# A change to a kernel

A Trainium2 kernel in raw Bass. Each change is traced through the code before it is run; then its result is given, and at the end why.

## The inputs

From the reference program:

~~~python
D_MODEL = 1024
BATCH = 1
SEQ = 512
DEPTH = 2
DEC_BATCH = 8
DEC_SEQ = 1
PAST_LEN = 4096
PAGE_SIZE = 128
N_MIXERS = 2
N_SSD_LAYERS = (DEPTH + N_MIXERS - 1) // N_MIXERS
N_SC_LAYERS = DEPTH // N_MIXERS
SSD_EXPAND = 2
D_INNER = SSD_EXPAND * D_MODEL
SSD_HEAD_DIM = 64
SSD_HEADS = D_INNER // SSD_HEAD_DIM
SSD_GROUPS = 4
D_STATE = 128
SSD_CONV_K = 4
SSD_CONV_DIM = D_INNER + 2 * SSD_GROUPS * D_STATE
SSD_IN_DIM = D_INNER + SSD_CONV_DIM + SSD_HEADS
CHUNK = 128
SC_EXPAND = 2
D_SC = SC_EXPAND * D_MODEL
SC_CONV_K = 3
SC_IN_DIM = 4 * D_SC
EPS = 1e-5
kernel_name = "ssd_shortconv_hybrid_step"
_drawn_inputs = setup_inputs
def setup_inputs(seed: int = 0) -> dict:
    key = jax.random.key(seed)
    ks = jax.random.split(key, 20)
    f32 = jnp.float32
    nrm = lambda k, s, sc: jax.random.normal(k, s, f32) * sc
    dt_init = jnp.exp(jax.random.uniform(ks[9], (N_SSD_LAYERS, SSD_HEADS), f32,
                                         minval=math.log(1e-3), maxval=math.log(1e-1)))
    return {
        "x_prompt": nrm(ks[0], (BATCH, SEQ, D_MODEL), 1.0),
        "x_sample": nrm(ks[1], (DEC_BATCH, DEC_SEQ, D_MODEL), 1.0),
        "state_ssm": nrm(ks[2], (N_SSD_LAYERS, DEC_BATCH, SSD_HEADS, SSD_HEAD_DIM, D_STATE), 0.3),
        "state_ssm_conv": nrm(ks[3], (N_SSD_LAYERS, DEC_BATCH, SSD_CONV_K - 1, SSD_CONV_DIM), 1.0),
        "state_sconv": nrm(ks[4], (N_SC_LAYERS, DEC_BATCH, SC_CONV_K - 1, D_SC), 1.0),
        "norm_w": 1.0 + nrm(ks[5], (DEPTH, D_MODEL), 0.02),
        "final_norm_w": 1.0 + nrm(ks[6], (D_MODEL,), 0.02),
        "ssd_w_in": nrm(ks[7], (N_SSD_LAYERS, D_MODEL, SSD_IN_DIM), D_MODEL ** -0.5),
        "ssd_conv_w": nrm(ks[8], (N_SSD_LAYERS, SSD_CONV_K, SSD_CONV_DIM), SSD_CONV_K ** -0.5),
        "ssd_conv_b": nrm(ks[10], (N_SSD_LAYERS, SSD_CONV_DIM), 0.02),
        "ssd_dt_bias": dt_init + jnp.log(-jnp.expm1(-dt_init)),
        "ssd_A_log": jnp.log(jax.random.uniform(ks[11], (N_SSD_LAYERS, SSD_HEADS), f32, minval=1.0, maxval=16.0)),
        "ssd_D": 1.0 + nrm(ks[12], (N_SSD_LAYERS, SSD_HEADS), 0.02),
        "ssd_norm_w": 1.0 + nrm(ks[13], (N_SSD_LAYERS, D_INNER), 0.02),
        "ssd_w_out": nrm(ks[14], (N_SSD_LAYERS, D_INNER, D_MODEL), D_INNER ** -0.5),
        "sc_w_in": nrm(ks[15], (N_SC_LAYERS, D_MODEL, SC_IN_DIM), D_MODEL ** -0.5),
        "sc_conv_w": nrm(ks[16], (N_SC_LAYERS, SC_CONV_K, D_SC), SC_CONV_K ** -0.5),
        "sc_w_out": nrm(ks[17], (N_SC_LAYERS, D_SC, D_MODEL), D_SC ** -0.5),
    }
def setup_inputs(seed=0):
    import zlib
    import numpy as np
    out = dict(_drawn_inputs(seed))
    spreads = {}
    factors = {}
    for name, (base, spread) in spreads.items():
        noise = np.random.default_rng([zlib.crc32(name.encode()), seed]).standard_normal(out[name].shape)
        drawn = base * np.exp(spread * noise) if base else spread * noise
        out[name] = __import__('jax').numpy.asarray(drawn.astype(out[name].dtype))
    for name, factor in factors.items():
        out[name] = (out[name] * factor).astype(out[name].dtype)
    return out
~~~

## The kernel

This version passes the check below. Parts that the changes do not touch are left out, as marked.

~~~python
from contextlib import ExitStack
import concourse.bass as bass
from concourse import mybir
F32 = mybir.dt.float32
F32R = mybir.dt.float32r
ALU = mybir.AluOpType
ACT = mybir.ActivationFunctionType
AX = mybir.AxisListType.X
ds = bass.ds
P = 128
D = 1024
SEQ = 512
NB = 8
T = SEQ + NB
TH = T // 2
KT = D // P
DI = 2048
HEADS, HD, GROUPS, NS = 32, 64, 4, 128
Q = 128
NC = SEQ // Q
XBC = DI + 2 * GROUPS * NS
TILES = DI // P
STEPS = TILES // GROUPS
# ... lines 24 to 26 left out
RAW, SLOT = 2, 4
LN_EXP, SILU = 6, 18
PRE0, PRE1 = TAPS0 - 1, TAPS1 - 1
COL0 = 512 - TH
# ... lines 31 to 39 left out
LAYER0 = [(g, what) for g, order in enumerate((FIRST, MIDDLE, MIDDLE, LAST, AFTER)) for what in order]
NUMBER = {chunk: n for n, chunk in enumerate(LAYER0)}
PASSES = range(GROUPS)
PAIR, USER = {}, {}
for _g, _what in LAYER0:
    for _part in range(2 if _what[0] in "ol" else 1):
        PAIR[_g, _what, _part] = (len(PAIR) % 2, len(PAIR) // 2)
        USER[PAIR[_g, _what, _part]] = (_g, _what, _part)
ADDED = {chunk: n for n, chunk in enumerate(c for c in PAIR if c[1][0] in "ol")}
def out_name(g, c):
    return f"l{c}" if (g, f"l{c}") in NUMBER else f"o{c}"
IN1 = len(LAYER0)
OUT1 = IN1 + 4 * TILES
CHUNKS = OUT1 + 16
def hybrid_step(nc, ins, outs):
    x_prompt, x_sample = ins["x_prompt"], ins["x_sample"]
    with ExitStack() as ctx:
        def sb(name, shape, dt=F32):
            return ctx.enter_context(nc.sbuf_tensor(name, shape, dt))
        def sem(name):
            return ctx.enter_context(nc.semaphore(name))
        pair = [ctx.enter_context(nc.psum_tensor(f"pair{i}", [P, 1024], F32)) for i in range(2)]
        bank = [pair[i // 2][:, i % 2 * 512:(i % 2 + 1) * 512] for i in range(4)]
        bank += [ctx.enter_context(nc.psum_tensor(f"bank{i}", [P, 512], F32)) for i in range(4, 8)]
        def half(p, hb):
            return pair[p][:, COL0 + hb * TH:COL0 + (hb + 1) * TH]
        def whole(p):
            return pair[p][:, COL0:COL0 + T]
        xT = sb("xT", [P, KT, T])
        hhi = sb("hhi", [P, KT, T], F32R)
        hlo = sb("hlo", [P, KT, T], F32R)
        raw = sb("raw", [P, RAW, 1024])
        whi = sb("whi", [P, SLOT, 1024], F32R)
        wlo = sb("wlo", [P, SLOT, 1024], F32R)
# ... lines 74 to 101 left out
        cst1 = sb("cst1", [P, TILES, NB, PRE1])
        tail0 = sb("tail0", [P, TAIL0, CT_TILES])
        dbc = sb("dbc", [P, HEADS])
        dch = sb("dch", [P, TILES])
# ... lines 106 to 111 left out
        dtch = sb("dtch", [P, TILES, NB])
        dcch = sb("dcch", [P, TILES, NB])
# ... lines 114 to 139 left out
        dwr = abc[:, 0, 0:KT * HEADS].rearrange("p (k h) -> p k h", h=HEADS)
        dws = yhf[:, 0:KT * 2 * HEADS].rearrange("p (k h) -> p k h", h=2 * HEADS)
# ... lines 142 to 145 left out
        tail1 = cst0[:, :, :, :].rearrange("p t b k -> p (t b k)")[:, 0:TAIL1 * TILES].rearrange("p (r t) -> p r t", t=TILES)
        dcf = dcch[:, :, :].rearrange("p t b -> p (t b)")
        def cw0(k, t):
            return colA[:, ds(k * CT_TILES + t, 1)]
        def cb0(t):
            return colA[:, ds(TAPS0 * CT_TILES + t, 1)]
        n0 = TAPS0 * CT_TILES + CT_TILES
        n1, nf, ng, c1 = 0, KT, 2 * KT, 2 * KT + TILES
# ... lines 154 to 157 left out
        w_in1 = ins["sc_w_in"][0].rearrange("(k p) n -> p k n", p=P)
        w_out1 = ins["sc_w_out"][0].rearrange("(k p) n -> p k n", p=P)
# ... lines 160 to 166 left out
        raw_in = [sem(f"raw_in{s}") for s in range(SLOT)]
        hi_done = sem("hi_done")
        lo_done = sem("lo_done")
# ... lines 170 to 200 left out
        stat_mm, rs_done, r2_done, xsum_done, ys_done = (sem(n) for n in ("stat_mm", "rs_done", "r2_done", "xsum_done", "ys_done"))
        yg_hi, yg_lo = sem("yg_hi"), sem("yg_lo")
        y_hi, y_lo = sem("y_hi"), sem("y_lo")
        res_done = sem("res_done")
        out_mm, out_evac, evac_a = sem("out_mm"), sem("out_evac"), sem("evac_a")
        u_done, cg_free, xin_free, z_free, bg_free = (sem(n) for n in ("u_done", "cg_free", "xin_free", "z_free", "bg_free"))
# ... lines 207 to 212 stand in the diff
            return row[:, SEQ:T]
        def y_tile(g, q):
            return ybuf[:, g % 2 * STEPS + q, :]
        def y_slot(r):
            r = r % TILES
            return (yhi[:, r, :], ylo[:, r, :]) if r < 4 else (hhi[:, (r - 4) % 8, :], hlo[:, (r - 4) % 8, :])
        def y_slot_free(eng, r):
            if r >= TILES:
                used = r - TILES if r % TILES < 4 or 8 <= r % TILES < 12 else r - 8
            elif r >= 12:
# ... lines 223 to 225 left out
            if r >= 4:
                eng.wait_ge(proj_done, OUT1 + used // 2 + 1)
# ... lines 228 to 230 left out
        def _(sp):
            def load(n, i, src):
                slot = i % RAW
                count = sp.snap(n + (1 + SLOT - RAW))
                sp.wait_ge(hi_done, count)
                sp.sem_inc(turnstile, 1)
                sp.wait_ge(lo_done, count)
                sp.sem_inc(turnstile, 1)
                k = src.shape[1]
                sp.dma_start(raw[:, slot, :].rearrange("p (k n) -> p k n", k=k), src).then_inc(raw_in[slot], 16)
            for t in range(4):
                sp.dma_start(x_nat[t], x_prompt[0, t * P:(t + 1) * P, :]).then_inc(x_in[t], 16)
            for n, (g, what) in enumerate(LAYER0):
                if n == 1:
                    sp.dma_start(dwr[:, :, :], w_in0[:, :, DI + XBC:DI + XBC + HEADS]).then_inc(dtw_in, 16)
                if what[0] in "ol":
                    c = int(what[1])
                    load(n, n, w_out0[:, (g - 1) * STEPS:g * STEPS, c * 256:(c + 1) * 256])
                else:
                    if what == "B":
                        col = 2 * DI + g * NS
                    elif what == "C":
                        col = 2 * DI + (GROUPS + g) * NS
                    else:
                        col = (g * STEPS + int(what[1])) * P + (DI if what[0] == "x" else 0)
                    load(n, n, w_in0[:, :, col:col + P])
            def load_out(base, w):
                with sp.Fori(0, 2) as half:
                    for c in range(8):
                        load(half * 8 + (base + c), c, w[:, 2 * c:2 * c + 2, ds(sp.snap(half * 512), 512)])
            with sp.Fori(0, TILES) as j:
                for m, part in enumerate((3, 1, 2, 0)):
                    load(j * 4 + (IN1 + m), m, w_in1[:, :, ds(sp.snap(j * P + part * DI), P)])
            load_out(OUT1, w_out1)
            sp.dma_start(outs["new_ssm_conv_s"][0, :, 0:PRE0 - 1, :], ins["state_ssm_conv"][0, :, 1:PRE0, :]).then_inc(direct_st, 16)
            sp.dma_start(outs["new_sconv_s"][0, :, 0:PRE1 - 1, :], ins["state_sconv"][0, :, 1:PRE1, :]).then_inc(direct_st, 16)
            sp.wait_ge(tail_c, 1)
            cp = outs["new_ssm_conv_p"][0, 0].rearrange("r (t c) -> (r t) c", c=P)
            csv = outs["new_ssm_conv_s"][0, :, PRE0 - 1, :].rearrange("b (t c) -> b t c", c=P)
            sp.dma_start(cp, tb0[0:72, 0, :]).then_inc(tail_st, 16)
            sp.dma_start(csv[0], tb0[72:96, 0, :]).then_inc(tail_st, 16)
            for b in range(1, NB):
                i, o = (b + 3) // 4, (b + 3) % 4 * CT_TILES
                sp.dma_start(csv[b], tb0[o:o + CT_TILES, i, :]).then_inc(tail_st, 16)
            sp.wait_ge(tail_c, 2)
            sp.dma_start(outs["new_sconv_p"][0, 0].rearrange("r (t c) -> (r t) c", c=P), tb1[0:32, 0, :]).then_inc(tail_st, 16)
            ssv = outs["new_sconv_s"][0, :, PRE1 - 1, :].rearrange("b (t c) -> b t c", c=P)
            for b in range(NB):
                i, o = (b + 2) // 5, (b + 2) % 5 * TILES
                sp.dma_start(ssv[b], tb1[o:o + TILES, i, :]).then_inc(tail_st, 16)
            for t in range(5):
                sp.wait_ge(fin_ev, t + 1)
                sp.wait_ge(evac_a, t + 1)
                if t < 4:
                    sp.dma_start(outs["y_prompt"][0, t * P:(t + 1) * P, :], x_nat[t]).then_inc(y_st, 16)
                else:
                    sp.dma_start(outs["y_sample"][:, 0, :], x_nat[4]).then_inc(y_st, 16)
            sp.wait_ge(y_st, 5 * 16)
            sp.wait_ge(tail_st, 18 * 16)
            sp.wait_ge(direct_st, 2 * 16)
        @block.gpsimd
        def _(pool):
# ... lines 293 to 295 left out
            pool.affine_select(out=ident[:, :], in_=ident[:, :], compare_op=ALU.not_equal, fill=1.0, base=0,
                               pattern=[[-1, P]], channel_multiplier=1).then_inc(consts, 1)
            pool.affine_select(out=mask[:, :], in_=mask[:, :], compare_op=ALU.is_ge, fill=0.0, base=0,
# ... lines 299 to 311 left out
            pool.sem_inc(lo_done, SLOT)
            pool.sem_inc(sqs_done, 1)
            def low(n, slot, turn):
                pool.wait_ge(hi_done, n + (1 + SLOT))
                pool.wait_ge(raw_in[slot % RAW], turn)
                pool.tensor_tensor(wlo[:, slot, :], raw[:, slot % RAW, :], whi[:, slot, :].bitcast(F32), ALU.subtract).then_inc(lo_done, 1)
            pool.wait_ge(xss_root, 1)
            pool.tensor_scalar(xs_norm, x_nat[4], ssq[0:NB, 4:5], None, ALU.mult).then_inc(xsn_done, 1)
            low(0, 0, 16)
            pool.wait_ge(dtw_hi, 1)
            pool.tensor_tensor(dws[:, :, HEADS:2 * HEADS], dwr[:, :, :], dws[:, :, 0:HEADS].bitcast(F32), ALU.subtract).then_inc(dtw_lo, 1)
            low(1, 1, 16)
            low(2, 2, 32)
            pool.wait_ge(xn_t, KT)
            pool.memset(sqs[:, :, :], 0.0).then_inc(sqs_zero, 1)
            def early_low():
                low(3, 3, 32)
            pool.wait_ge(sqs_zero, 1)
            def weigh(g, q):
# ... lines 331 to 338 left out
                scale = dte[:, :, g * 8 + 2 * q:g * 8 + 2 * q + 2].unsqueeze(3).broadcast_to([P, NC, 2, HD])
                pool.sem_inc(turnstile_p, 1)
                pool.tensor_tensor(xdd[:, :, :].rearrange("p c (h d) -> p c h d", h=2),
                                   xd[:, :, :].rearrange("p c (h d) -> p c h d", h=2), scale, ALU.mult).then_inc(xdd_done, 1)
# ... lines 343 to 357 left out
            def last_squares(g):
# ... lines 359 to 362 left out
                pool.sem_inc(turnstile_p, 1)
                pool.tensor_tensor(sqb[:, :], y_tile(g, 3), y_tile(g, 3), ALU.mult).then_inc(sqp_done, 1)
            def add_squares(g, q):
# ... lines 366 to 373 left out
                pool.sem_inc(turnstile_p, 1)
                pool.tensor_tensor(sqs[:, g, :], sqs[:, g, :], sqb[:, :], ALU.add).then_inc(sqs_done, 1)
# ... lines 376 to 393 left out
                weigh(g, 3)
                inject(g, 2)
            read_out(3, 2)
            add_squares(3, 1)
            inject(3, 3)
            read_out(3, 3)
# ... lines 400 to 405 stand in the diff
            act.sem_inc(fin_st, 16)
            for s in range(2):
                act.sem_inc(st_st[s], 16)
            act.sem_inc(ech_done, 1)
            act.sem_inc(bcd_out, 16)
            act.dma_start(x_nat[4], x_sample[:, 0, :]).then_inc(x_in[4], 16)
# ... lines 412 to 414 left out
            def logs(parts, n, factor=0):
                for dst, src in parts:
                    ln = act.activation(dst, src, ACT.Ln, scale=1.0 / n, bias=eps[0:dst.shape[0], factor:factor + 1])
                ln.then_inc(ln_done, 1)
            def roots(parts, done, count):
                act.wait_ge(ln_done, count)
                for dst, _ in parts:
                    ex = act.activation(dst, dst, ACT.Exp, scale=-0.5)
                ex.then_inc(done, 1)
            def group_parts(g):
                return (sqs[:, g, 0:TH], bank[6][:, 0:TH]), (sqs[:, g, TH:T], bank[7][:, 0:TH])
            def high(n, slot, turn):
                act.wait_ge(raw_in[slot % RAW], turn)
                act.activation(whi[:, slot, :], raw[:, slot % RAW, :], ACT.Copy).then_inc(hi_done, 1)
# ... lines 429 to 432 left out
            def x_sum(t):
# ... lines 434 to 436 left out
                act.activation(sqj[t % 2], x_nat[t], ACT.Square, scale=D ** -0.5, accum_out=ssq[:, t:t + 1]).then_inc(ssq_done, 1)
            def x_rstd(t):
# ... lines 439 to 442 left out
                act.activation(r, r, ACT.Exp, scale=-0.5).then_inc(x_root, 1)
            def x_rstd_sample():
# ... lines 445 to 448 left out
                act.activation(r, r, ACT.Exp, scale=-0.5).then_inc(xss_root, 1)
            def h_high(k):
                act.wait_ge(row_c, 1)
                act.wait_ge(xn_t, k + 1)
                act.activation(hhi[:, k, 0:SEQ], bank[k][:, :], ACT.Copy, scale=colA[:, n0 + k:n0 + k + 1]).then_inc(h_hi, 1)
# ... lines 454 to 464 left out
            act.activation(hhi[:, :, SEQ:T], xs_w.rearrange("p (k b) -> p k b", b=NB), ACT.Copy).then_inc(hs_hi, 1)
# ... lines 466 to 468 left out
            for k in range(2, KT):
                h_high(k)
            act.wait_ge(dtw_in, 16)
            act.activation(dws[:, :, 0:HEADS], dwr[:, :, :], ACT.Copy).then_inc(dtw_hi, 1)
# ... lines 473 to 476 left out
            def copy_cache():
                act.wait_ge(par_t, 1)
                for i in range(2):
                    act.wait_ge(cs_t, i + 1)
                    act.activation(cst0[:, i * 12:(i + 1) * 12, :, :].rearrange("p t b k -> p (t b k)"),
                                   bank[4 + i][:, 0:288], ACT.Copy).then_inc(cs_c, 1)
                    if i == 0:
                        act.activation(colB[:, :], bank[4][:, 288:368], ACT.Copy).then_inc(par_c, 1)
            def copy_short_cache():
                act.wait_ge(ss_t, 1)
                act.activation(cst1[:, :, :, :].rearrange("p t b k -> p (t b k)"), bank[4][:, 0:256], ACT.Copy).then_inc(ss_c, 1)
            def copy_x(j):
                for i in range(2):
                    k = 2 * j + i
                    act.wait_ge(xt_done, k + 1)
                    act.activation(xT[:, k, 0:SEQ], bank[4 + 2 * (j % 2) + i][:, :], ACT.Copy).then_inc(xt_out, 1)
            def dt_exp():
# ... lines 494 to 496 left out
                act.activation(dte_, dta, ACT.Exp, scale=-1.0).then_inc(dt_s, 1)
            def dt_log():
# ... lines 499 to 501 left out
                act.activation(dtT, dtl, ACT.Exp, scale=-1.0).then_inc(dt_s, 1)
# ... lines 503 to 510 left out
            def copy_columns():
                act.wait_ge(col_t, 1)
                act.activation(acol[:, :, :].rearrange("p c h -> p (c h)"), bank[7][:, 0:P], ACT.Copy).then_inc(dt_s, 1)
                act.activation(dtcol[:, :, :].rearrange("p c h -> p (c h)"), bank[7][:, P:2 * P], ACT.Copy).then_inc(dt_s, 1)
# ... lines 515 to 543 left out
            def tanh_z(g, q):
# ... lines 545 to 552 left out
                act.activation(th[:, :], whole(p), ACT.Tanh, scale=0.5).then_inc(zt_done, 1)
# ... lines 554 to 560 left out
            def y_high(g, q):
# ... lines 562 to 566 left out
                act.activation(yhi[:, q, :], y_tile(g, q), ACT.Copy).then_inc(yg_hi, 1)
# ... lines 568 to 576 left out
            def segments(g, q):
# ... lines 578 to 584 left out
                for h in range(2):
                    for c in range(NC):
                        e = act.activation(em[:, h, c * Q:(c + 1) * Q], abc[:, h, c * Q:(c + 1) * Q], ACT.Relu,
                                           scale=-1.0, bias=acol[:, c, 2 * i + h:2 * i + h + 1])
                e.then_inc(seg_done, 1)
            def decay(g, q):
# ... lines 591 to 593 left out
                act.activation(em[:, :, :], em[:, :, :], ACT.Exp, scale=-1.0).then_inc(e_done, 1)
# ... lines 595 to 602 left out
            def copy_turned(g):
# ... lines 604 to 608 left out
                act.activation(Bs[:, :, :].rearrange("p c n -> p (c n)"), bank[4][:, :], ACT.Copy).then_inc(bs_done, 1)
# ... lines 610 to 665 left out
            def copy_tails():
                act.wait_ge(tail_t, 1)
                act.activation(tb0[:, 0:2, :], bank[5][0:96, 0:2 * P].rearrange("p (i c) -> p i c", c=P), ACT.Copy)
                act.activation(tb0[0:72, 2, :], bank[5][0:72, 2 * P:3 * P], ACT.Copy).then_inc(tail_c, 1)
            def x_weigh0(k):
                act.wait_ge(res_done, k + 1)
                act.wait_ge(proj_done, NUMBER[3, "z3"] + 1)
                act.activation(hhi[:, k, :], xT[:, k, :], ACT.Copy, scale=colB[:, n1 + k:n1 + k + 1]).then_inc(h_hi, 1)
# ... lines 674 to 831 left out
            def out_phase(base):
                def x_weigh(k):
                    act.wait_ge(sq_done, 3 * GROUPS + KT + k + 1)
                    act.activation(xT[:, k, :], xT[:, k, :], ACT.Copy, scale=colB[:, nf + k:nf + k + 1]).then_inc(wf_done, 1)
                act.wait_ge(tail_t, 2)
                act.activation(tb1[:, :, :], bank[5][0:80, 0:2 * P].rearrange("p (i c) -> p i c", c=P), ACT.Copy).then_inc(tail_c, 1)
# ... lines 838 to 840 left out
                def next_high(c):
                    n = base + c + SLOT
                    if n < CHUNKS:
                        act.wait_ge(proj_done, base + c + 1)
                        high(n, n % SLOT, (n // RAW + 1) * 16)
# ... lines 846 to 855 left out
                for k in range(4, KT):
# ... lines 857 to 860 left out
            parts = (sqs[:, 1, 0:TH], bank[6][:, 0:TH]), (sqs[:, 1, TH:T], bank[7][:, 0:TH])
# ... lines 862 to 864 left out
            def y_high1(r):
                if r < TILES:
                    act.wait_ge(bg_free, r + 2)
                y_slot_free(act, r)
                act.activation(y_slot(r)[0], y_tile1(r % TILES), ACT.Copy).then_inc(y_hi, 1)
            def block1(j, ahead=0):
                for m in range(4):
                    if m == 3:
                        for r in range(ahead):
# ... lines 874 to 879 stand in the diff
                        act.activation(th[:, :], zh[:, 1, :], ACT.Silu).then_inc(sl_done, 1)
            with act.Fori(0, TILES - 1) as j:
                block1(j)
            block1(TILES - 1, 4)
            out_phase(OUT1)
# ... lines 885 to 889 left out
            for t in range(5):
                rows = P if t < 4 else NB
                act.wait_ge(fin_tr, t + 1)
                act.activation(x_nat[t][:, 0:512], bank[2 * t % 8][0:rows, :], ACT.Copy, scale=ssq[0:rows, t:t + 1]).then_inc(fin_ev, 1)
# ... lines 894 to 897 left out
        def _(dve):
            dve.sem_inc(silu_done, 1)
            dve.sem_inc(yo_done, 1)
            dve.sem_inc(gate_done, 2)
            dve.sem_inc(yr_done, 1)
            dve.sem_inc(fin_done, 1)
            dve.sem_inc(yd_done, 1)
            dve.sem_inc(sz_done, 1)
            dve.sem_inc(out_evac, 4)
            for s in (cg_free, xin_free, z_free, bg_free, slr_done):
                dve.sem_inc(s, 1)
            def low(n, slot):
                dve.wait_ge(hi_done, n + (1 + SLOT))
                dve.tensor_tensor(wlo[:, slot, :], raw[:, slot % RAW, :], whi[:, slot, :].bitcast(F32), ALU.subtract).then_inc(lo_done, 1)
# ... lines 912 to 914 left out
            dve.tensor_reduce(ssq[0:NB, 4:5], xs_norm, AX, ALU.add).then_inc(xss_sum, 1)
# ... lines 916 to 928 left out
            dve.tensor_tensor(xs_w.rearrange("p (k b) -> p k b", b=NB), bank[7][:, 384:448].rearrange("p (k b) -> p k b", b=NB),
                              colA[:, n0:P].unsqueeze(2).broadcast_to([P, KT, NB]), ALU.mult).then_inc(xsw_done, 1)
# ... lines 931 to 935 left out
            for k in range(KT):
# ... lines 937 to 942 left out
            def dt_bias():
                dve.wait_ge(par_in, 112)
                dve.wait_ge(dt_mm, 1)
                halves = (bank[6], slice(0, TH)), (bank[7], slice(TH, T))
                for b, cols in halves:
                    dve.tensor_scalar(dtv[:, cols], b[0:HEADS, 0:TH], hcol[:, 0:1], None, ALU.add).then_inc(dt_sum, 1)
                dve.wait_ge(dt_sum, 2)
                for b, cols in halves:
                    dve.tensor_tensor(dtv[:, cols], dtv[:, cols], b[HEADS:2 * HEADS, 0:TH], ALU.add).then_inc(dt_v, 1)
                dve.wait_ge(dt_s, 1)
                dve.tensor_scalar(hcol[:, 3:4], hcol[:, 2:3], -1.0, None, ALU.mult).then_inc(dt_v, 1)
            def dt_plus():
                dve.wait_ge(dt_s, 3)
                dve.tensor_scalar(dtw, dte_, 1.0, None, ALU.add).then_inc(dt_v, 1)
                dve.wait_ge(dt_v, 4)
                dve.tensor_scalar(dta, dtw, -1.0, None, ALU.add).then_inc(dt_v, 1)
# ... lines 959 to 961 left out
            def dt_join():
# ... lines 963 to 965 left out
                dve.scalar_tensor_tensor(dtl, dtv, 0.0, dtl, ALU.max, ALU.add).then_inc(dt_v, 1)
                dve.wait_ge(dt_v, 8)
                dve.tensor_tensor(dtT, dtl, dte_, ALU.add).then_inc(dt_v, 1)
                dve.wait_ge(dt_v, 9)
                dve.tensor_scalar(dta, dtT, hcol[:, 3:4], None, ALU.mult).then_inc(dt_v, 1)
            def dt_scan():
                dve.wait_ge(dt_v, 10)
                for c in range(NC):
                    dve.tensor_tensor_scan(aT[:, c * Q:(c + 1) * Q], ones[0:HEADS, :], dta[:, c * Q:(c + 1) * Q], 0.0,
                                           ALU.mult, ALU.add).then_inc(dt_v, 1)
# ... lines 976 to 988 left out
            def by_channel():
                dve.wait_ge(smb_done, 1)
                for half, lo in ((0, 0), (1, HD)):
# ... lines 992 to 995 left out
                    dve.tensor_copy(dch[rows, :], dbc[rows, :].rearrange("p (j h) -> p j h", h=2)[:, :, half]).then_inc(dt_v, 1)
            def next_low(g, what):
# ... lines 998 to 1000 left out
                dve.wait_ge(lo_done, 2 * SLOT)
                low(n + SLOT, n % SLOT)
            def cache_taps():
# ... lines 1004 to 1009 left out
                dve.tensor_tensor(rows[0], rows[0], rows[1], ALU.add).then_inc(cst_done, 1)
                dve.wait_ge(cst_done, 4)
                dve.tensor_tensor(rows[0], rows[0], rows[2], ALU.add).then_inc(cst_done, 1)
                dve.wait_ge(cst_done, 5)
                b = colA[:, TAPS0 * CT_TILES:n0].unsqueeze(2).broadcast_to([P, CT_TILES, NB])
                dve.tensor_tensor(rows[0], rows[0], b, ALU.add).then_inc(dec_done, 1)
# ... lines 1016 to 1028 left out
            def silu(g, e):
# ... lines 1030 to 1046 left out
                dve.scalar_tensor_tensor(dst, thx[:, :], 1.0, acc[:, 0:T], ALU.add, ALU.mult).then_inc(silu_done, 1)
# ... lines 1048 to 1062 left out
            def residual0(g, what, part):
# ... lines 1064 to 1072 left out
                if g > 1:
                    dve.wait_ge(res_add, ADDED[g - 1, out_name(g - 1, c), part] + 1)
                else:
                    dve.wait_ge(xt_out, k + 1)
                dve.tensor_tensor(xT[:, k, :], xT[:, k, :], whole(p), ALU.add).then_inc(res_add, 1)
                if g == GROUPS:
                    dve.wait_ge(res_add, ADDED[g, what, part] + 1)
                    dve.sem_inc(res_done, 1)
# ... lines 1081 to 1092 left out
            def weigh_dt(g, q):
# ... lines 1094 to 1102 left out
                scale = dtcol[:, :, 2 * i:2 * i + 2].unsqueeze(3).broadcast_to([P, NC, 2, HD])
                dve.tensor_tensor(xd[:, :, :].rearrange("p c (h d) -> p c h d", h=2),
                                  bank[4][:, :].rearrange("p (c h d) -> p c h d", c=NC, h=2), scale, ALU.mult).then_inc(xd_done, 1)
# ... lines 1106 to 1112 left out
            def recur(g, q):
# ... lines 1114 to 1122 left out
                for c in range(1, NC):
                    dve.wait_ge(rec, 7 * i + 2 * c - 1)
                    for h in range(2):
                        dve.scalar_tensor_tensor(hs[:, c, h * HD:(h + 1) * HD], hs[:, c - 1, h * HD:(h + 1) * HD],
                                                 cdbc[:, c, 2 * i + h:2 * i + h + 1],
                                                 bank[5][:, c * P + h * HD:c * P + (h + 1) * HD],
                                                 ALU.mult, ALU.add).then_inc(rec, 1)
            def skip(g, q):
# ... lines 1131 to 1135 left out
                if i == 0:
                    dve.wait_ge(dt_v, 23)
                    dve.wait_ge(xt_done, KT)
# ... lines 1139 to 1142 left out
                dve.scalar_tensor_tensor(yt[:, 0:SEQ], xs[:, q % 2, 0:SEQ], d, bank[6][:, :], ALU.mult, ALU.add).then_inc(yd_done, 1)
# ... lines 1144 to 1155 left out
            def add_earlier(g, q):
# ... lines 1157 to 1162 left out
                dve.tensor_tensor(yt[:, Q:SEQ], yt[:, Q:SEQ], yob[:, :], ALU.add).then_inc(y_done, 1)
# ... lines 1164 to 1173 left out
            def sample_add(g, q):
# ... lines 1175 to 1179 left out
                dve.tensor_tensor(st[:, q % 2, :], st[:, q % 2, :], tdf, ALU.add).then_inc(st_new, 1)
            def sample_out(g, q):
# ... lines 1182 to 1185 left out
                dve.tensor_reduce(yr[:, :], tdec, AX, ALU.add).then_inc(yr_done, 1)
# ... lines 1187 to 1189 left out
                dve.tensor_tensor(yt, yt, yr[:, :], ALU.add).then_inc(ydec_done, 1)
            def silu_z(g, q):
# ... lines 1192 to 1196 left out
                dve.scalar_tensor_tensor(zh[:, q % 2, :], th[:, :], 1.0, whole(p), ALU.add, ALU.mult).then_inc(sz_done, 1)
# ... lines 1198 to 1206 left out
            def add_square(layer, k):
                dve.wait_ge(sq_done, 3 * GROUPS + KT * layer + k + 1)
                if k > 1:
                    dve.wait_ge(xsum_done, 7 * layer + k - 1)
                dve.tensor_tensor(sqs[:, 0, :], sqs[:, 0, :], sqb[:, :], ALU.add).then_inc(xsum_done, 1)
            def x_low(k):
                dve.wait_ge(h_hi, KT + k + 1)
# ... lines 1214 to 1407 left out
            def out_phase(base):
                def next_low(c):
                    if base + c + SLOT < CHUNKS:
                        low(base + c + SLOT, c % SLOT)
                for r in range(4, 2 * TILES):
                    if r == TILES + 6:
                        for i in range(4):
                            residual(base, 0, i)
# ... lines 1416 to 1423 left out
                for i in range(4):
                    residual(base, 1, i)
# ... lines 1426 to 1429 left out
            def residual(base, half, i):
                if i < 3:
                    dve.wait_ge(out_mm, 3 * half + i + 1)
                else:
                    dve.wait_ge(proj_done, base + 8 * (half + 1))
                k = 4 * half + i
                dve.wait_ge(h_hi, 2 * KT)
                dve.tensor_tensor(xT[:, k, 0:TH], xT[:, k, 0:TH], bank[2 * i][:, 0:TH], ALU.add)
                dve.tensor_tensor(xT[:, k, TH:T], xT[:, k, TH:T], bank[2 * i + 1][:, 0:TH], ALU.add).then_inc(out_evac, 1)
# ... lines 1439 to 1443 left out
            def y_low1(r):
                dve.wait_ge(y_hi, r + 1)
                if r < TILES:
# ... lines 1447 to 1449 left out
                dve.tensor_tensor(lo, y_tile1(r % TILES), hi.bitcast(F32), ALU.subtract).then_inc(y_lo, 1)
            def block1(J, side, ahead=0):
                for jj in range(2):
                    j = J * 2 + (2 * STEPS * side + jj)
                    yt = (ybuf2 if side else ybuf)[:, ds(J * 2 + jj, 1), :].squeeze(1)
                    row = ext[:, jj, 0:EXT1]
                    dec = row[:, DEC1:EXT1].rearrange("p (b k) -> p b k", k=TAPS1)
                    u, zr, cv, c2 = zh[:, 0, :], zh[:, 1, :], acc[:, 0:CONV1], thx[:, 0:T]
                    dve.wait_ge(proj_done, j * 4 + (IN1 + 1))
                    dve.tensor_tensor(zr[:, 0:TH], bank[0][:, 0:TH], r1[:, 0:TH], ALU.mult)
                    dve.tensor_tensor(zr[:, TH:T], bank[1][:, 0:TH], r1[:, TH:T], ALU.mult).then_inc(z_free, 1)
                    low(j * 4 + (IN1 + SLOT), 0)
                    dve.wait_ge(proj_done, j * 4 + (IN1 + 2))
                    dve.tensor_tensor(u[:, 0:TH], bank[2][:, 0:TH], r2[:, 0:TH], ALU.mult).then_inc(u_done, 1)
                    dve.tensor_tensor(u[:, TH:T], bank[3][:, 0:TH], r2[:, TH:T], ALU.mult).then_inc(cg_free, 1)
                    dve.tensor_copy(dec[:, :, 0:PRE1], cst1[:, ds(j, 1), :, :].squeeze(1)).then_inc(cs1_done, 1)
                    low(j * 4 + (IN1 + 1 + SLOT), 1)
                    dve.wait_ge(sl_done, j + 1)
                    dve.tensor_tensor(c2, th[:, :], r1, ALU.mult).then_inc(slr_done, 1)
                    dve.wait_ge(proj_done, j * 4 + (IN1 + 3))
                    dve.wait_ge(cg_free, j + 2)
                    dve.tensor_tensor(row[:, PRE1:PRE1 + TH], bank[4][:, 0:TH], u[:, 0:TH], ALU.mult)
                    dve.tensor_tensor(row[:, PRE1 + TH:PRE1 + SEQ], bank[5][:, 0:SEQ - TH], u[:, TH:SEQ], ALU.mult)
                    dve.tensor_tensor(dec[:, :, PRE1], bank[5][:, SEQ - TH:TH], u[:, SEQ:T], ALU.mult).then_inc(xin_free, 1)
                    dve.wait_ge(xin_free, j + 2)
                    dve.tensor_scalar(cv, row[:, 0:CONV1], colB[:, ds(j + c1, 1)], None, ALU.mult).then_inc(tap1, 1)
                    dve.tensor_copy(tail1[:, 0:PRE1, ds(j, 1)].squeeze(2), row[:, SEQ:SEQ + PRE1])
                    dve.tensor_copy(tail1[:, PRE1:TAIL1, ds(j, 1)].squeeze(2), dec[:, :, PRE1]).then_inc(tail1_done, 1)
                    for k in range(1, TAPS1):
                        dve.wait_ge(tap1, j * 3 + k)
                        dve.scalar_tensor_tensor(cv, row[:, k:k + CONV1], colB[:, ds(j + (c1 + k * TILES), 1)], cv,
                                                 ALU.mult, ALU.add).then_inc(tap1, 1)
                    dve.wait_ge(tap1, j * 3 + 3)
                    dve.wait_ge(slr_done, j + 2)
                    dve.tensor_tensor(c2[:, 0:SEQ], c2[:, 0:SEQ], cv[:, 0:SEQ], ALU.mult)
                    dve.tensor_tensor(c2[:, SEQ:T], c2[:, SEQ:T], cv[:, DEC1:CONV1:TAPS1], ALU.mult).then_inc(c2_done, 1)
                    dve.wait_ge(c2_done, j + 1)
                    low(j * 4 + (IN1 + 2 + SLOT), 2)
                    for r in range(ahead * jj):
                        y_low1(r)
# ... lines 1490 to 1496 stand in the diff
                dve.wait_ge(st_st[b], 16 * 9)
            with dve.Fori(0, STEPS - 1) as J:
                block1(J, 1)
            block1(STEPS - 1, 1, 4)
            out_phase(OUT1)
            dve.wait_ge(col_rms, 1)
# ... lines 1503 to 1508 left out
        def _(pe):
            pe.sem_inc(sd_done, 1)
            def transpose(dst, src):
                n = src.shape[0]
                return pe.matmul(dst, src, ident[0:n, 0:n], is_transpose=True, start=True, stop=True)
            pe.wait_ge(consts, 7)
            pe.wait_ge(x_in[4], 16)
            for k in range(KT):
                transpose(bank[7][:, 448 + k * NB:448 + (k + 1) * NB], x_nat[4][:, k * P:(k + 1) * P])
            pe.wait_ge(xn_done, 1)
            for k in range(KT):
                transpose(bank[k][:, 0:P], x_norm[0][:, k * P:(k + 1) * P])
            pe.wait_ge(xsn_done, 1)
            for k in range(KT):
# ... lines 1523 to 1526 left out
            for t in range(1, 4):
                for k in range(KT):
# ... lines 1529 to 1534 left out
                    if t == 3 and k == KT // 2:
# ... lines 1536 to 1539 left out
            def project_dt():
                pe.wait_ge(dtw_hi, 1)
                pe.wait_ge(dtw_lo, 1)
                pe.wait_ge(h_lo, KT)
                for k in range(KT):
                    for i, h in enumerate((hhi, hlo)):
                        for half in range(2):
                            mm = pe.matmul(bank[6 + half][0:2 * HEADS, 0:TH], dws[:, k, :], h[:, k, half * TH:(half + 1) * TH],
                                           start=(k == 0 and i == 0), stop=(k == KT - 1 and i == 1))
                mm.then_inc(dt_mm, 1)
            def turn_cache():
                pe.wait_ge(par_in, 112)
                pe.wait_ge(h_lo, KT)
# ... lines 1553 to 1558 left out
            def turn_short_cache():
                pe.wait_ge(ss_in, 16)
                pe.wait_ge(xt_out, 6)
                for t in range(TILES):
                    mm = transpose(bank[4][:, t * 16:(t + 1) * 16], ss_nat[:, t * P:(t + 1) * P])
                mm.then_inc(ss_t, 1)
            def turn_x(j):
                if j == 0:
                    pe.wait_ge(cs_c, 2)
                elif j == 1:
# ... lines 1569 to 1576 left out
            def project_first(b0, b1):
                halves = (b0, slice(0, TH)), (b1, slice(TH, T))
                pe.wait_ge(hi_done, SLOT + 1)
# ... lines 1580 to 1582 left out
                for k in range(KT):
                    pe.wait_ge(h_lo, k + 1)
                    for i, h in enumerate((hhi, hlo)):
                        for b, cols in halves:
                            pe.matmul(b, whi[:, 0, k * P:(k + 1) * P], h[:, k, cols], start=(k == 0 and i == 0), stop=False)
                pe.wait_ge(lo_done, SLOT + 1)
                for k in range(KT):
                    for b, cols in halves:
                        mm = pe.matmul(b, wlo[:, 0, k * P:(k + 1) * P], hhi[:, k, cols], start=False, stop=(k == KT - 1))
                mm.then_inc(proj_done, 1)
            def project(n, slot, b0, b1, h_ready=None):
                pe.wait_ge(hi_done, n + (SLOT + 1))
                pe.wait_ge(lo_done, n + (SLOT + 1))
                for k in range(KT):
                    if h_ready is not None:
                        pe.wait_ge(h_hi, h_ready + k + 1)
                        pe.wait_ge(h_lo, h_ready + k + 1)
                    for i, (w, h) in enumerate(((whi, hhi), (whi, hlo), (wlo, hhi))):
                        for b, cols in ((b0, slice(0, TH)), (b1, slice(TH, T))):
                            mm = pe.matmul(b, w[:, slot, k * P:(k + 1) * P], h[:, k, cols],
                                           start=(k == 0 and i == 0), stop=(k == KT - 1 and i == 2))
                mm.then_inc(proj_done, 1)
            def columns():
                pe.wait_ge(dt_v, 16)
                pe.wait_ge(xt_out, KT)
# ... lines 1608 to 1620 left out
            def pair_empty(p, turn):
                if turn == 0:
                    pe.wait_ge(zero_done, p + 1)
                    return
                g, what, part = USER[p, turn - 1]
                if what in CONVED:
                    pe.wait_ge(conv_done, g * 6 + CONVED.index(what) + 1)
                elif what[0] == "z":
                    pe.wait_ge(sz_done, g * STEPS + int(what[1]) + 2)
                else:
                    pe.wait_ge(res_add, ADDED[g, what, part] + 1)
            def proj(g, what):
# ... lines 1633 to 1635 left out
                p, turn = PAIR[g, what, 0]
                pair_empty(p, turn)
                if n == 0:
                    project_first(half(p, 0), half(p, 1))
                else:
                    project(n, n % SLOT, half(p, 0), half(p, 1))
            def out_part(g, what, part):
# ... lines 1643 to 1645 left out
                slot = n % SLOT
                p, turn = PAIR[g, what, part]
                pe.wait_ge(hi_done, n + (SLOT + 1))
                pe.wait_ge(lo_done, n + (SLOT + 1))
                pair_empty(p, turn)
                for k in range(STEPS):
                    pe.wait_ge(yg_hi, (g - 1) * STEPS + k + 1)
                    pe.wait_ge(yg_lo, (g - 1) * STEPS + k + 1)
                    for i, (w, y) in enumerate(((whi, yhi), (whi, ylo), (wlo, yhi))):
                        for hb in range(2):
                            mm = pe.matmul(half(p, hb),
                                           w[:, slot, k * 256 + part * P:k * 256 + (part + 1) * P],
                                           y[:, k, hb * TH:(hb + 1) * TH],
                                           start=(k == 0 and i == 0), stop=(k == STEPS - 1 and i == 2))
                mm.then_inc(proj_done if part else half_done, 1)
# ... lines 1661 to 1693 left out
            def turn_bc(g):
# ... lines 1695 to 1700 left out
                else:
                    pe.wait_ge(xt_out, KT)
                transpose(bank[6][0:NB, 0:NS], dec_conv(BT))
                transpose(bank[6][0:NB, NS:2 * NS], dec_conv(CT)).then_inc(bct_done, 1)
            def turn(g, q):
# ... lines 1706 to 1767 left out
            for g in range(-1, GROUPS):
                turn(g, 3)
# ... lines 1770 to 1804 left out
                turn(g + 1, 0)
                proj(g + 1, 'x2')
                within(g + 1, 0)
                turn(g + 1, 1)
# ... lines 1809 to 1815 left out
                turn(g + 1, 2)
# ... lines 1817 to 1824 left out
                chunk_states(g + 1, 2)
            out_part(4, 'o2', 0)
            out_part(4, 'o2', 1)
            out_part(4, 'o3', 0)
            out_part(4, 'o3', 1)
            def out_phase(base):
                with pe.Fori(0, 2) as half:
                    for c in range(8):
                        pe.wait_ge(hi_done, half * 8 + (base + c + SLOT + 1))
                        pe.wait_ge(lo_done, half * 8 + (base + c + SLOT + 1))
                        pe.wait_ge(y_hi, half * 16 + (2 * c + 2))
                        pe.wait_ge(y_lo, half * 16 + (2 * c + 2))
                        for i in range(4):
                            if c == 0:
                                pe.wait_ge(out_evac, half * 4 + (i + 1))
                            if c == 0 and i == 2:
                                pe.wait_ge(tail_c, 2)
                            if c == 0 and i == 3:
                                pe.wait_ge(bg_free, TILES + 1)
                            for kk in range(2):
                                yh, yl = y_slot(2 * c + kk)
                                for v, (w, y) in enumerate(((whi, yh), (whi, yl), (wlo, yh))):
                                    for hb in range(2):
                                        mm = pe.matmul(bank[2 * i + hb][:, 0:TH],
                                                       w[:, c % SLOT, kk * 512 + i * P:kk * 512 + (i + 1) * P],
                                                       y[:, hb * TH:(hb + 1) * TH],
# ... lines 1851 to 1853 left out
                                mm.then_inc(out_mm, 1)
                        mm.then_inc(proj_done, 1)
            def block1(j, first=False):
                def part(m, h_ready=None):
                    if first and m < 2:
                        pe.wait_ge(res_add, ADDED[GROUPS, "o3", m] + 1)
                    if first and m == 2:
                        pe.wait_ge(xd_done, TILES)
                        pe.wait_ge(tail_c, 1)
                    project(j * 4 + (IN1 + m), m, bank[2 * m][:, 0:TH], bank[2 * m + 1][:, 0:TH], h_ready)
                pe.wait_ge(z_free, j + 1)
                part(0, KT if first else None)
                pe.wait_ge(cg_free, j + 1)
                part(1)
                pe.wait_ge(xin_free, j + 1)
                part(2)
                if first:
                    pe.wait_ge(xsum_done, 7)
                    pe.wait_ge(ln_done, GROUPS)
                    for half in range(2):
                        mm = pe.matmul(bank[6 + half][:, 0:TH], ones[:, :], sqs[:, 0, half * TH:(half + 1) * TH], start=True, stop=True)
# ... lines 1875 to 1877 left out
                part(3)
            block1(0, first=True)
            with pe.Fori(1, TILES) as j:
                block1(j)
            pe.wait_ge(tail1_done, TILES)
            pe.wait_ge(xin_free, TILES + 1)
# ... lines 1884 to 1887 left out
            out_phase(OUT1)
# ... lines 1889 to 1916 left out
_OUTS = {"y_prompt": (1, SEQ, D), "y_sample": (NB, 1, D), "new_ssm_p": (1, 1, HEADS, HD, NS),
         "new_ssm_conv_p": (1, 1, PRE0, XBC), "new_sconv_p": (1, 1, PRE1, DI), "new_ssm_s": (1, NB, HEADS, HD, NS),
         "new_ssm_conv_s": (1, NB, PRE0, XBC), "new_sconv_s": (1, NB, PRE1, DI)}
def kernel(**inputs):
# ... lines 1921 to 1925 left out
    ins = {n: nc.dram_tensor(f"in_{n}", arrays[f"in_{n}"].shape, F32, kind="ExternalInput").ap() for n in _INS}
# ... lines 1927 to 1930 left out
~~~

## The check

Each version is built for the chip and then run in the instruction-level simulator with its race detector on. The run must end, and the outputs must be finite and agree with the reference within bounds. A version can fail by a data race, a semaphore race, a deadlock, NaN or inf, wrong values, a read of memory that it has not written, or a refusal by the build. The simulator fills memory that was never written with NaN and refuses most reads of bytes that still belong to an earlier tile.

## Change 1, to the kernel above

~~~diff
--- before.py
+++ after.py
@@ -207,6 +207,7 @@
         cs1_done, tail1_done, tap1, sl_done, slr_done, c2_done = (sem(n) for n in ("cs1_done", "tail1_done", "tap1", "sl_done", "slr_done", "c2_done"))
         wf_done, fin_tr, fin_ev, col_sq, col_rms, y_st = (sem(n) for n in ("wf_done", "fin_tr", "fin_ev", "col_sq", "col_rms", "y_st"))
         direct_st = sem("direct_st")
+        neg_done, acc_lo = sem("neg_done"), sem("acc_lo")
         turnstile, turnstile_p = sem("turnstile"), sem("turnstile_p")
         block = ctx.enter_context(nc.Block())
         def dec_conv(row):
@@ -400,6 +401,9 @@
             add_squares(3, 2)
             last_squares(3)
             add_squares(3, 3)
+            for j in range(TILES - 1):
+                pool.wait_ge(neg_done, j + 1)
+                pool.dma_start(wlo[:, 3, :].bitcast(F32), raw[:, 1, :], accum_op=ALU.add).then_inc(acc_lo, 16)
         @block.scalar
         def _(act):
             act.sem_inc(hi_done, SLOT)
@@ -874,6 +878,8 @@
                             y_high1(r)
                     act.wait_ge(proj_done, j * 4 + (IN1 + m + 1))
                     high(j * 4 + (IN1 + m + SLOT), m, j * 32 + ((IN1 + m + SLOT) // RAW + 1) * 16)
+                    if m == 3 and not ahead:
+                        act.activation(wlo[:, 3, :], raw[:, 1, :], ACT.Copy, scale=-1.0).then_inc(neg_done, 1)
                     if m == 0:
                         act.wait_ge(z_free, j + 2)
                         act.wait_ge(slr_done, j + 1)
@@ -1490,7 +1496,11 @@
                     dve.wait_ge(proj_done, j * 4 + (IN1 + 4))
                     dve.tensor_tensor(yt[:, 0:TH], bank[6][:, 0:TH], c2[:, 0:TH], ALU.mult)
                     dve.tensor_tensor(yt[:, TH:T], bank[7][:, 0:TH], c2[:, TH:T], ALU.mult).then_inc(bg_free, 1)
-                    low(j * 4 + (IN1 + 3 + SLOT), 3)
+                    if ahead:
+                        low(j * 4 + (IN1 + 3 + SLOT), 3)
+                    else:
+                        dve.wait_ge(acc_lo, j * 16 + 16)
+                        dve.sem_inc(lo_done, 1)
             with dve.Fori(0, STEPS) as J:
                 block1(J, 0)
             for b in range(2):
~~~

### Trace

1. The hunks in order.
   - Two semaphores are added, `neg_done` and `acc_lo`.
   - Pool gains 15 turns: wait `neg_done`, then an accumulating DMA from `raw[:, 1, :]` into `wlo[:, 3, :]`, with `acc_lo` += 16.
   - In `block1` at m == 3 without `ahead`, Act writes `wlo[:, 3, :]` = -raw and increments `neg_done`.
   - DVE keeps `low(..., 3)` only if `ahead`. Otherwise it waits on `acc_lo` and increments `lo_done` from the sequencer.

2. Arithmetic. The Act output is F32R, just as `high` writes `whi`, so slot 3 first holds the rounded -raw, which is -whi. The DMA adds raw through an F32 view and leaves raw - whi, the value `low` made. Source and destination are both [128, 1024] F32. The Trainium skill's DMA page ties accumulation to SWDGE, issued from GpSimd, and `pool.dma_start` satisfies that. The values hold if nothing else touches the slot.

3. Is `wlo` slot 3 free when Act writes it? At j = 0, Act has passed `act.wait_ge(proj_done, IN1 + 4)`. PE has then finished chunk IN1+3, the last reader of slot 3. At j = 7 the wait is IN1+32, the same relation. The slot is free.

4. Is raw slot 1 held long enough? The next load there is chunk n+2, which waits for `hi_done` and `lo_done` of at least n + 5, so it needs the low of n. On the new path the chain is Act read, `neg_done`, DMA, `acc_lo`, DVE, `lo_done`. The reload follows all of it.

5. Counts on `acc_lo`. DVE waits for 16 at j = 0, 128 at j = 7 and 224 at j = 13. The DMA of j+1 needs `neg_done` = j+2, hence a projection that needed the `lo_done` DVE gives after `acc_lo` = 16(j+1). Two DMAs therefore do not share a partial count while DVE takes the new path, and no increments mix in these turns.

6. The sequencer increment. Before it stand `low(..., 2)` with its engine increment and two multiplies into `yt`. No wait names the completion of that low. The `acc_lo` chain does not supply one: the load of chunk j*4+IN1+7 needs lows only through chunk j*4+IN1+5. The Trainium skill's PSUM page says a sequencer instruction waits only for dispatch of earlier engine work. The count for slot 2 could thus in principle be met early. In time, the low started before the multiplies, and the accumulating DMA takes about 2 µs, so an actual inversion is unlikely. This remains a possible semaphore race.

7. Do the three loops agree on which j take the new path? Act runs `act.Fori(0, TILES - 1)` with ahead = 0, so j = 0..14, then `block1(TILES - 1, 4)` for j = 15. It issues 15 negations. Pool runs `range(TILES - 1)`, j = 0..14, 15 DMAs. DVE handles two j per call: `Fori(0, STEPS)` with side 0 gives 0..7, `Fori(0, STEPS - 1)` with side 1 gives 8..13, and `block1(STEPS - 1, 1, 4)` gives J = 3, so j = 3*2 + 8 + jj = 14 and 15. The new test is `if ahead:`, not `ahead * jj`, so at j = 14 it is true and DVE takes the old `low`.

8. The j = 14 turn. Chunk IN1+63 goes to slot 3. Act issues `high`, which increments `hi_done`, then `act.activation(wlo[:, 3, :], ..., scale=-1.0)`. DVE, past `proj_done` IN1+60 and its multiplies, waits in `low` only for `hi_done` and writes `wlo[:, 3, :]`. No wait on `neg_done` or `acc_lo` stands before it. Two engines write the same 4096 bytes per partition with nothing ordering them.

9. The same turn goes further. Pool's 15th DMA reads and rewrites `wlo[:, 3, :]` after `neg_done` = 15, while DVE's `low` has released `lo_done`. PE may then read slot 3 for block 15, part 3, and SP may refill raw slot 1 under the DMA source. If the DMA lands after DVE's write, slot 3 holds raw added to low. No line waits for `acc_lo` = 240.

10. Deadlock. At j = 14 DVE does not need `acc_lo`, and Pool's 15 waits are matched by 15 negations. At j = 15 Act adds none and Pool asks for none. Nothing stalls.

11. Weighing. Steps 8 and 9 are unordered on every schedule, since the order is missing from the program itself. Step 6 comes earlier in the run but rests on how a sequencer increment is judged against an older engine increment. The forecast is a data race on `wlo` slot 3 at j = 14, with a semaphore race as the lesser possibility.

Verdict before the run: it fails with a data race (chance of passing: 3 in 100).

### Result

The version failed with a semaphore race.

~~~text
SemaphoreRace: DVE (I-4125) increments semaphore 115:lo_done from 67 to 68 and is not ordered after SP (I-349)'s wait for it >= 67, which can be met by DVE (I-4104) (incremented it to 67) and also by this update: on hardware the wait may pass after either.
~~~

## Trying a fix

Step 6 found it: DVE I-4125, `dve.sem_inc(lo_done, 1)` to 68, may overtake I-4104, the slot-2 low giving 67, which SP I-349 counts. The sequencer must wait for that low's count first. Steps 7 to 9's j = 14 mismatch needs `ahead * jj`.

~~~diff
--- before.py
+++ after.py
@@ -1497,7 +1497,8 @@
                     dve.tensor_tensor(yt[:, 0:TH], bank[6][:, 0:TH], c2[:, 0:TH], ALU.mult)
                     dve.tensor_tensor(yt[:, TH:T], bank[7][:, 0:TH], c2[:, TH:T], ALU.mult).then_inc(bg_free, 1)
-                    if ahead:
+                    if ahead * jj:
                         low(j * 4 + (IN1 + 3 + SLOT), 3)
                     else:
+                        dve.wait_ge(lo_done, j * 4 + (IN1 + 3 + 2 * SLOT))
                         dve.wait_ge(acc_lo, j * 16 + 16)
                         dve.sem_inc(lo_done, 1)
~~~

Before chunk n's increment `lo_done` stands at n + 4, which the new wait asks for, so every counted low precedes the sequencer's increment. It needs only earlier DVE work and cannot stall. With `ahead * jj`, DVE takes the old path only at j = 15; its wait at j = 14 is 240, matching 15 DMAs. The remaining risk is the detector's treatment of the accumulating DMA in later turns, which the first message stopped short of. A pass is likely. Chance of passing: 88 in 100.

The patched version passed the check.

The run confirms that the patched version passes; it was not run on a chip. The wait on `lo_done` cures the message's fault: the sequencer's increment now follows completion of the slot-2 low. It gives up none of the 15 accumulating DMAs. `if ahead * jj:` matches DVE to them at j = 14, but no run tested that hunk alone, nor showed the fault that it mends.

## Why change 1 failed

The rule is in the Trainium skill's PSUM page: a sequencer instruction follows dispatch of earlier engine work, not its completion. In the passing kernel this increment rode on a DVE `tensor_tensor`, behind the slot-2 low in the FIFO. A chip has the same hole: raw slot 0 could be refilled, or PE could read `wlo` slot 2, too early. How often is not run.

The trace in hindsight. Step 6 reached the cause and its chain, then set it aside on time: "an actual inversion is unlikely". The check asks whether an order exists, and step 6 had just shown that none does. Step 11 ranked it "the lesser possibility", although the increment is in the first trip, j = 0, while steps 8 and 9 concern j = 14. The rule cited in step 6, with the printed `sp.wait_ge(lo_done, count)`, was enough to forecast a semaphore race.

Step 4 followed only raw slot 1. It did not ask about slot 0, whose reload waits for exactly the count that the new increment can supply.

Steps 7 to 9 describe a real second fault by the printed code, though no run reached it: `if ahead:` is true at j = 14.

To carry over. When an engine-attached increment becomes a standalone `sem_inc` on the same semaphore, look at each wait that does not count it but that it could help to meet. The increment must be ordered after that wait, or after the completion of the increments that the wait counts; the wait on `lo_done` gives the second order. Rank a missing order by its first trip rather than by likely timing.
